# A change to a kernel

A Trainium2 kernel in raw Bass. Each change is traced through the code before it is run; then its result is given, and at the end why.

## The inputs

From the reference program:

~~~python
D_MODEL = 1024
BATCH = 1
SEQ = 512
DEPTH = 2
SSM_GROUP = 16
N_GROUPS = D_MODEL // SSM_GROUP
SSM_STATE = 64
N_HEADS = 16
HEAD_DIM = D_MODEL // N_HEADS
ATTN_DIM = N_HEADS * HEAD_DIM
D_FF = 4 * D_MODEL
Q_BLOCK = 128
N_A_LAYERS = DEPTH // 2
N_B_LAYERS = DEPTH - N_A_LAYERS
RMS_EPS = 1e-6
DT_MIN = 1e-3
DT_MAX = 1e-1
DEPTH_2 = 1
MEM_LEN = 256
DIFF_HEADS = 8
DIFF_HEAD_DIM = 64
DIFF_V_DIM = 2 * DIFF_HEAD_DIM
DIFF_QK_WIDTH = DIFF_HEADS * 2 * DIFF_HEAD_DIM
DIFF_WIDTH = DIFF_HEADS * DIFF_V_DIM
CONV_WIDTH = D_MODEL
CONV_K = 3
MEM_HEADS = 4
MEM_HEAD_DIM = 256
MEM_WIDTH = MEM_HEADS * MEM_HEAD_DIM
N_BRANCH = 3
D_FF_2 = 4 * D_MODEL
NORM_EPS = 1e-6
MASK_VALUE = -1e30
SPLIT_SIZES = (DIFF_QK_WIDTH, DIFF_QK_WIDTH, DIFF_WIDTH, 3 * CONV_WIDTH, MEM_WIDTH, N_BRANCH * D_MODEL)
SPLIT_POINTS = tuple(int(v) for v in np.cumsum(SPLIT_SIZES)[:-1])
PROJ_WIDTH = int(sum(SPLIT_SIZES))
_drawn_inputs = setup_inputs
def setup_inputs(seed=0):
    out = dict(first_inputs(seed))
    for name, value in second_inputs(seed + 1).items():
        if name != "x":
            out[name + "_2"] = value
    return out
def setup_inputs(seed=0):
    import zlib
    import numpy as np
    out = dict(_drawn_inputs(seed))
    spreads = {}
    factors = {'ssm_a_re': 64.0,
     'norm_mem_g_2': 8.0,
     'q_norm_g_2': 6.577,
     'k_norm_g_2': 6.163,
     'lam_k1_2': 2.997,
     'lam_q2_2': 24.141,
     'lam_k2_2': 64.0,
     'subln_g_2': 11.855,
     'mq_norm_g_2': 8.0,
     'mk_norm_g_2': 8.0,
     'norm_mlp_g_2': 3.802}
    for name, (base, spread) in spreads.items():
        noise = np.random.default_rng([zlib.crc32(name.encode()), seed]).standard_normal(out[name].shape)
        drawn = base * np.exp(spread * noise) if base else spread * noise
        out[name] = __import__('jax').numpy.asarray(drawn.astype(out[name].dtype))
    for name, factor in factors.items():
        out[name] = (out[name] * factor).astype(out[name].dtype)
    return out
~~~

## The kernel

This version passes the check below. Parts that the changes do not touch are left out, as marked.

~~~python
import math
from contextlib import ExitStack
import numpy as np
import concourse.bass as bass
from concourse import mybir
F32 = mybir.dt.float32
F32R = mybir.dt.float32r
BF16 = mybir.dt.bfloat16
ACT = mybir.ActivationFunctionType
ALU = mybir.AluOpType
AX = mybir.AxisListType
P = 128
D = 1024
L = 512
KC = D // P
TB = L // P
DFF = 4 * D
QUARTERS = DFF // D
# ... lines 19 to 31 left out
HD = 64
# ... lines 33 to 36 left out
STAGES = [("glu", 16)]
# ... lines 38 to 45 left out
FIRST, COUNT, NSLAB = {}, dict(STAGES), 0
for _n, _c in STAGES:
# ... lines 48 to 53 stand in the diff
E_OFF = [P * n * (n + 1) // 2 for n in range(TB)]
PERS = [D, 256, 128]
LAM_INIT = 0.8 - 0.6 * math.exp(-0.3 * 0)
class Slab:
# ... lines 58 to 64 stand in the diff
        return n if self.it is None else self.it * (16 * self.body // RAW) + n
    def chunk(self, per=1):
        n = self.idx // per
        return n if self.it is None else self.it * (self.body // per) + n
# ... lines 69 to 71 left out
class Counts:
    def __init__(self):
        self.n, self.it, self.per = {}, None, {}
    def up(self, sem, by=1):
        self.n[sem] = self.n.get(sem, 0) + by
        return self.now(sem)
    def now(self, sem, d=0):
        n = self.n.get(sem, 0) + d
        return n if self.it is None or not self.per.get(sem) else self.it * self.per[sem] + n
def loop(eng, cnt, times, per):
    before = {s: cnt.n.get(s, 0) for s in per}
    with eng.Fori(0, times) as it:
        cnt.it, cnt.per = it, per
        yield it
        cnt.it, cnt.per = None, {}
# ... lines 87 to 89 left out
def slabs(eng, cnt, name, per, body=4, peel=0):
    first, count = FIRST[name], COUNT[name]
    if first + count == NSLAB:
        peel = count // body
    for s in range(min(peel * body, count)):
        yield Slab(first + s, s, None, 0)
    turns = count // body - peel
    if count % body or turns < 2:
        for s in range(peel * body, count):
            yield Slab(first + s, s, None, 0)
        return
    for it in loop(eng, cnt, turns, per):
        for s in range(body):
            yield Slab(first + peel * body + s, peel * body + s, it, body)
def two_blocks(nc, a):
    ctx = ExitStack()
    base = 16512
    KB = 1024
    def at(name, off, shape, dt=F32):
        return nc.alloc_sbuf_tensor_at(name, [P] + list(shape), dt, offset=base + off)
    R = at("resid", 0, [KC, L])
    raw = at("w_raw", 16 * KB, [RAW, D])
    WH = at("w_hi", 32 * KB, [2, D], F32R)
    WL = at("w_lo", 40 * KB, [2, D], F32R)
# ... lines 114 to 116 left out
    P1, P2, P3, P4 = (64 + 32 * i for i in range(4))
    XH, XL = at("x_hi", P1 * KB, [KC, L], F32R), at("x_lo", (P1 + 16) * KB, [KC, L], F32R)
# ... lines 119 to 124 stand in the diff
    F_E = [at("fox_e0", (P4 + 16) * KB, [NE]), at("fox_e1", (P4 + 2) * KB, [NE])]
    F_PH, F_PL = at("fox_ph", (P4 + 21) * KB, [NE], F32R), at("fox_pl", (P4 + 26) * KB, [NE], F32R)
    FQA, FQB = at("fox_qa", 48 * KB, [2, L], F32R), at("fox_qb", 52 * KB, [2, L], F32R)
    FKA, FKB = at("fox_ka", 56 * KB, [2, L], F32R), at("fox_kb", 60 * KB, [2, L], F32R)
# ... lines 129 to 131 left out
    FROW = [HD, 0]
# ... lines 133 to 151 left out
    S = ss("ssm_s", G * NK * 4, [G, NK])
# ... lines 153 to 180 left out
    def sm(name, shape, dt=F32):
        nonlocal so
        n = int(np.prod(shape)) * 4
        n += -n % 32
        so += n
# ... lines 186 to 192 stand in the diff
    onesd = onesr[:].bitcast(F32)
    ones_build = RB[:, P:3 * P].rearrange("p (i n) -> p i n", i=2)
# ... lines 195 to 204 left out
    mx, sums, rs = sm("mx", [2, TB]), sm("sums", [2, TB]), sm("rs", [2, TB])
# ... lines 206 to 221 left out
    with ctx:
        LIN = [pb("lin0"), pb("lin1")]
        SCP = ctx.enter_context(nc.psum_tensor("sc", [P, 2 * 512], F32))
        SC = [SCP[:, 0:512], SCP[:, 512:1024], pb("sc2")]
        CS = [SC[0][:, 0:P], SC[2][:, 0:2 * P], SC[0][:, P:L], SC[1][:]]
        BANKS = ((3,), (2, 0), (1,))
# ... lines 228 to 233 stand in the diff
        TW = SCP[:].rearrange("p (g j c) -> p g j c", g=GB, j=CH)
        for i, n in enumerate("fr fi var rms".split()):
# ... lines 236 to 239 left out
        MB_OF = [TR[0], TR[1], TR[2], TR[2], SC[2], TR[2], SC[0], TR[0]]
        WB = (LIN[0], LIN[1], TR[0], TR[1], SC[2], TR[2], SC[0], SC[1])
        EARLY = {FIRST[n] + 2 + i: i for n in ('glu', 'fox_o',) for i in range(2)}
        def slot(sl):
            if sl.it is None and sl.at in EARLY:
                i = EARLY[sl.at]
# ... lines 246 to 257 stand in the diff
        s_out = sem("out_written")
        s_ss, s_ms, s_v, s_rt = sem("sumsq_ready"), sem("meansq_ready"), sem("var_ready"), sem("root_ready")
        s_sig, s_sq, s_tp = sem("sig_ready"), sem("square_ready"), sem("transposed")
        s_const = sem("consts_ready")
        s_sqh, s_aux = sem("square_hi"), sem("head_mean_read")
        s_pad, s_rows, s_frow = sem("fox_padded"), sem("f_rows"), [sem(f"f_ready{par}") for par in range(2)]
        s_qk, s_vt = sem("fox_qk_ready"), sem("fox_v_ready")
        s_dup, s_fold, s_sum = sem("fox_copies"), sem("fox_folded"), sem("fox_summed")
        s_sc, s_mx, s_e, s_p = sem("scores_done"), sem("max_ready"), sem("exp_ready"), sem("probs_ready")
        s_ph, s_pl, s_o, s_oh = sem("probs_hi"), sem("probs_lo"), sem("attn_out"), sem("attn_hi")
# ... lines 268 to 294 left out
        def _(sp):
            def load(slot, slab, full):
                sp.dma_start(raw[:, slot, :], a["w"][bass.ds(slab, 1), :, :].rearrange("a p n -> (a p) n")).then_inc(full, 16)
# ... lines 298 to 350 left out
            def loads(first, last):
                with sp.Fori(first // RAW, last // RAW) as it:
                    for s in range(RAW):
                        sp.wait_ge(s_lo, it * RAW + (s + 1 - RAW))
                        load(s, it * RAW + s, s_raw[s])
            def forget_rows(pair, par):
                h, f = 2 * pair + par, FROW[par]
                if pair:
                    sp.wait_ge(s_sc, 3 * (h - 1))
                else:
                    sp.wait_ge(s_pad, 1)
# ... lines 362 to 383 stand in the diff
            c = Counts()
            def linear(sl, xh, xl, cols=L, mid=None, ready=None, mid_at=3):
                wh, wl, bank = slot(sl)
                pe.wait_ge(s_lo, sl.done())
# ... lines 388 to 390 left out
                for k in range(KC):
                    if ready is not None:
                        pe.wait_ge(s_x, ready(k))
# ... lines 394 to 410 left out
            def stage(name, xh, xl, cols=L, ready=None, norm=False, mid=None, mid_at=3):
                first = ready is not None
                second = None
                for sl in slabs(pe, c, name, {}, peel=int(first)):
                    if second is not None:
                        linear(sl, xh, xl, cols, second, None, 2)
                    else:
                        linear(sl, xh, xl, cols, mid if first else None, ready if first else None, mid_at)
                    second = mean_square if first and norm else None
                    first = False
            mem_at = [0]
            def memory(n):
                for i in range(mem_at[0], mem_at[0] + n):
                    slab, k = divmod(i, KC)
                    pair, half = divmod(slab, 2)
                    bank = MB_OF[pair]
# ... lines 427 to 526 left out
            def glu_part(sl, chunks_of):
# ... lines 528 to 534 left out
                if chunks_of[-1] == KC - 1:
                    last.then_inc(s_used, 1)
            pe.wait_ge(s_z, 3)
            memory(16)
            for part in (range(0, KC // 2), range(KC // 2, KC - 2), range(KC - 2, KC)):
                for i in range(2):
                    glu_part(Slab(FIRST["glu"] + i, i, None, 0), part)
# ... lines 542 to 560 stand in the diff
                    pe.wait_ge(s_x, x_seen)
                    for b in range(blocks):
# ... lines 563 to 565 left out
                for sl in slabs(pe, c, name, {s_x: 4}, peel=1):
# ... lines 567 to 570 left out
                    if behind is not None and before is None:
                        behind()
# ... lines 573 to 579 stand in the diff
            forget_ready = chunks(2 * KC, 2)
            pe.wait_ge(s_lo, forget.done())
# ... lines 582 to 587 left out
            last.then_inc(s_used, 1)
# ... lines 589 to 599 left out
            def causal_transposes(E):
                for qb in (q for bank in BANKS for q in bank):
                    off = E_OFF[qb]
                    pe.wait_ge(s_p, c.up(s_p))
                    for kb in range(qb + 1):
                        bank, o, _ = prob_place(kb)
# ... lines 606 to 619 left out
            def fox_scores(h):
                pair, par = h // 2, h % 2
# ... lines 622 to 854 left out
            stage("merge_o", QH, QL, ready=chunks())
            mlp("mlp3")
# ... lines 857 to 869 stand in the diff
            def f32(ap):
                return ap.bitcast(F32)
            def hi(dst, src, scale=1.0):
                nc.scalar.activation(dst, src, ACT.Copy, scale=scale).then_inc(s_h, 1)
            def root(y, ms, per=D, ready=s_ms):
                act.wait_ge(ready, c.up(ready))
# ... lines 876 to 977 left out
            def row(t, n):
                return t[:, bass.ds(n, 1), :].rearrange("p a t -> p (a t)") if not isinstance(n, int) else t[:, n, :]
# ... lines 980 to 982 left out
            for sl in slabs(act, c, "glu", {s_t: 2}, peel=1):
                split_hi(sl)
                if sl.idx % 2:
                    n = sl.chunk(2)
                    act.wait_ge(s_used, sl.done())
                    nc.scalar.activation(SQ[:].rearrange("p (b i j) -> p j i b", i=SI, j=CH),
# ... lines 989 to 1006 stand in the diff
                            for g, dst in next_gain:
                                hi(row(dst, n), row(R, n), gain(g, n))
                            if squares:
                                nc.scalar.activation(row(XQ, n), row(R, n), ACT.Square).then_inc(s_xq, 1)
                                nc.scalar.activation(row(XQG, n), row(R, n), ACT.Square, scale=gain("final", n)).then_inc(s_xq, 1)
# ... lines 1012 to 1110 left out
            root(PSQ[:], TR[1][:])
            def squares(src, i=0):
# ... lines 1113 to 1119 stand in the diff
            def qk_hi(i):
                act.wait_ge(s_t, c.up(s_t))
# ... lines 1122 to 1143 left out
            def mem_queries(before_last):
                def group_his(g):
                    for i in range(2 * g, 2 * g + 2):
                        act.wait_ge(s_t, c.up(s_t))
                        hi(KH[:, i, :], MBUF[i % 4][:])
                for n in range(KC):
                    if n == KC - 1:
                        before_last()
                    if n % 2:
                        act.wait_ge(s_ms, c.up(s_ms))
# ... lines 1154 to 1160 stand in the diff
                root_and_half_square(ACC[:], AUX[:], T2[:], 2 * P)
                group_his(KC // 2 - 1)
            def dif_out(n):
                act.wait_ge(s_t, c.up(s_t))
                hi(QH[:, n, :], T[:])
            for h in range(DH):
                conv = [Slab(FIRST["conv"] + 3 * h + i, 3 * h + i, None, 0) for i in range(3)]
# ... lines 1168 to 1178 left out
                act.wait_ge(s_t, c.up(s_t))
                hi(KH[:, h, :], CY[:, h, :])
                act.wait_ge(s_o, c.up(s_o))
                nc.scalar.activation(HSQH[:], TR[0][:], ACT.Square).then_inc(s_sqh, 1)
                nc.scalar.activation(SQ[:], TR[0][:], ACT.Square).then_inc(s_sqh, 1)
                nc.scalar.activation(T[:], TR[0][:], ACT.Copy).then_inc(s_oh, 1)
            root_and_half_square(ACC[:], AUX[:], T2[:], 2 * HD)
# ... lines 1186 to 1192 stand in the diff
                    for h in range(MH):
                        act.dma_start(KR[:, 2 * h:2 * h + 2, :].rearrange("p j m -> p (j m)"), a["kv"][h]).then_inc(s_kvr, 16)
# ... lines 1195 to 1245 left out
            for h in range(MH):
                split_hi(Slab(FIRST["mem_g"] + 2 * h, 2 * h, None, 0))
                act.wait_ge(s_tp, c.up(s_tp))
                for kb in range(MB):
                    nc.scalar.activation(M_PH[:, kb, :], TR[kb][:], ACT.Copy).then_inc(s_ph, 1)
                if h + 1 < MH:
                    mem_exps()
                split_hi(Slab(FIRST["mem_g"] + 2 * h + 1, 2 * h + 1, None, 0))
# ... lines 1254 to 1260 stand in the diff
                split_hi(Slab(FIRST["mem_o"] + n, n, None, 0))
# ... lines 1262 to 1266 left out
        def _(dve):
            c = Counts()
            TT, STT, TS = nc.vector.tensor_tensor, nc.vector.scalar_tensor_tensor, nc.vector.tensor_scalar
            def after(ins):
                ins.then_inc(s_step, 1)
# ... lines 1272 to 1279 stand in the diff
                if sl.it is None and sl.at + 2 == FIRST["fox_f"]:
                    after(low)
                    packed = [t[:, b, :].rearrange("p (k c) -> p k c", c=P)[:, :, 2 * HEADS:3 * HEADS] for t in (WH, WL)]
# ... lines 1283 to 1289 stand in the diff
                STT(out=dst, in0=src, scalar=scale, in1=f32(h), op0=ALU.mult, op1=ALU.subtract).then_inc(ready, 1)
                c.up(ready)
            def row(t, n):
                return t[:, bass.ds(n, 1), :].rearrange("p a t -> p (a t)") if not isinstance(n, int) else t[:, n, :]
# ... lines 1294 to 1296 left out
            def split_read():
                dve.wait_ge(s_x, c.now(s_x))
# ... lines 1299 to 1441 left out
            for sl in slabs(dve, c, "glu", {s_sig: 2, s_t: 2, s_h: 2, s_x: 2}, peel=1):
# ... lines 1443 to 1447 left out
                else:
# ... lines 1449 to 1451 left out
                    TT(T[:], VAL[:], SQ[:], ALU.mult).then_inc(s_evac, 1)
                    dve.wait_ge(s_evac, sl.done())
                    TT(row(R, n), row(R, n), T[:], ALU.add).then_inc(s_t, 1)
                    split_lo(sl)
# ... lines 1456 to 1483 stand in the diff
                            if not ends:
                                split_lo(sl)
                            if last and next_gain:
                                dve.wait_ge(s_evac, sl.done())
                                for g, h, l in next_gain:
# ... lines 1489 to 1495 stand in the diff
                    dve.wait_ge(s_used, sl.done())
                    TT((T, T2)[sl.idx % 2][:, 0:cols], LIN[sl.at % 2][:, 0:cols], rb, ALU.mult).then_inc(s_evac, 1)
# ... lines 1498 to 1616 left out
            def residual(name, g, together=0):
                def added(sl):
                    n = sl.chunk()
                    dve.wait_ge(s_used, sl.done())
                    TT(row(R, n), row(R, n), slot(sl)[2][:], ALU.add).then_inc(s_evac, 1)
# ... lines 1622 to 1654 left out
            STT(out=SQ[:], in0=ACC[:], scalar=EPS, in1=PSQ[:], op0=ALU.mult, op1=ALU.add).then_inc(s_xcomb, 1)
            split_lo(Slab(FIRST["dif_q"], 0, None, 0))
            inv_root(RB[:], AUX[:], T2[:], EPS * EPS)
            resid_root = c.up(s_rt)
# ... lines 1659 to 1670 stand in the diff
            def query_keys(before_last):
                first = FIRST["dif_q"]
# ... lines 1673 to 1728 left out
            for h in range(DH):
                conv = [Slab(FIRST["conv"] + 3 * h + i, 3 * h + i, None, 0) for i in range(3)]
# ... lines 1731 to 1900 left out
        def _(pool):
            c = Counts()
            g_ = nc.gpsimd
            def after(ins):
                ins.then_inc(s_pstep, 1)
                pool.wait_ge(s_pstep, c.up(s_pstep))
# ... lines 1907 to 1959 left out
            def square_sum(src, n, cols=L, sq=PSQ):
                if isinstance(n, int) and n == 0:
                    after(g_.tensor_tensor(ACC[:, 0:cols], src, src, ALU.mult))
                else:
                    after(g_.tensor_tensor(sq[:, 0:cols], src, src, ALU.mult))
                    after(g_.tensor_tensor(ACC[:, 0:cols], ACC[:, 0:cols], sq[:, 0:cols], ALU.add))
            for n in range(KC):
# ... lines 1967 to 1985 stand in the diff
                    after(g_.tensor_tensor(total[:], squares[:, 0, :] if n == 1 else total[:], squares[:, n, :], ALU.add))
            pool.sem_inc(s_xsum, 1)
            def square_lo(hi):
                pool.wait_ge(s_sqh, c.up(s_sqh, 2))
                g_.tensor_tensor(SQL[:], SQ[:], hi[:].bitcast(F32), ALU.subtract).then_inc(s_sq, 1)
# ... lines 1991 to 1996 left out
            pool.sem_inc(s_ss, 1)
# ... lines 1998 to 2003 stand in the diff
    from concourse.bass_utils import run_bass_kernel_spmd
    x = {k: np.asarray(v) for k, v in inputs.items()}
    nc = bacc.Bacc("TRN2", target_bir_lowering=False, num_devices=1)
    def cols(w):
# ... lines 2008 to 2016 stand in the diff
    forget = np.zeros((D, P), np.float32)
    forget[:, 0:HEADS] = kvf[:, 2 * D:]
    forget[:, 2 * HEADS:3 * HEADS] = kvf[:, 2 * D:]
# ... lines 2020 to 2032 stand in the diff
    bg = x["b_gate_2"][0]
    vecs = dict(mlp0=x["mlp_norm"][0], mix1=x["mix_norm"][1], kv=x["kv_norm"], mlp1=x["mlp_norm"][1],
# ... lines 2035 to 2073 left out
~~~

## The check

Each version is built for the chip and then run in the instruction-level simulator with its race detector on. The run must end, and the outputs must be finite and agree with the reference within bounds. A version can fail by a data race, a semaphore race, a deadlock, NaN or inf, wrong values, a read of memory that it has not written, or a refusal by the build. The simulator fills memory that was never written with NaN and refuses most reads of bytes that still belong to an earlier tile.

## Change 1, to the kernel above

~~~diff
--- before.py
+++ after.py
@@ -48,6 +48,45 @@
     FIRST[_n] = NSLAB
     NSLAB += _c
 RAW = 4
+RUNS = [["mlp1.down0"], ["mlp1.down1"], ["mlp1.down2"], ["mlp2.down0"], ["mlp2.down1"], ["mlp2.down2"],
+        ["mlp3.down0"], ["mlp3.down1"], ["mlp3.down2", "mlp3.down3"]]
+PRODS = 7
+HALVES = 4
+class Run:
+    def __init__(self, stages):
+        self.stages = stages
+        self.first = FIRST[stages[0]]
+        self.pairs = len(stages) * KC // 2
+        self.n = self.pairs * PRODS
+        self.last = self.first + 2 * self.pairs
+        self.exits = self.last < NSLAB
+        self.quarter = [int(stages[p // (KC // 2)][-1]) for p in range(self.pairs)]
+    def half(self, g):
+        return (2 * (self.first % 2) + g) % HALVES
+RUN_AT, RUN_BEFORE, RUN_OF = {}, {}, {}
+_forms = _prods = _sums = 0
+for _r in (Run(_s) for _s in RUNS):
+    _r.forms, _r.prods, _r.sums = _forms, _prods, _sums
+    _forms += _r.n + (2 if _r.exits else 0)
+    _prods += _r.n
+    _sums += 4 * _r.pairs
+    for _n in _r.stages:
+        RUN_OF[_n] = _r
+    RUN_AT[_r.first], RUN_BEFORE[_r.first - 2] = _r, _r
+def pair_slab(at):
+    for r in RUN_AT.values():
+        if r.first <= at < r.last:
+            return r, (at - r.first) // 2, (at - r.first) % 2
+    return None
+ORD, _k = {}, 0
+for _at in range(NSLAB):
+    ORD[_at] = _k
+    _k += pair_slab(_at) is None
+ORD.update({_at: _at for _at in range(-2, 0)})
+CLASSIC = _k
+SUM_OF = {2: 3, 3: 1, 4: 2, 5: 4}
+T2_, T1_, N3_, N4_, B21_, B22_, B11_ = range(PRODS)
+MOVING = [B11_, B21_, T2_, T1_, N3_, B22_, N4_]
 MEM_SLABS, MEM_PAIRS, MEM_ROWS = 16, 8, 4
 VECS = ["mlp0", "mix1", "kv", "mlp1", "final", "mix_2", "memg", "mlp_2", "cw0", "cw1", "cw2", "bg0", "bg1", "bg2"]
 COLS = ["bf", "qg", "kg", "sub", "mq0", "mq1", "mk0", "mk1", "sgn"]
@@ -58,7 +97,7 @@
     def __init__(self, at, idx, it, body):
         self.at, self.idx, self.it, self.body = at, idx, it, body
     def done(self, d=0):
-        n = self.at + d + 1
+        n = ORD[self.at] + d + 1
         return n if self.it is None else self.it * self.body + n
     def raw_full(self, d=0):
         n = 16 * ((self.at + d) // RAW + 1)
@@ -119,6 +158,14 @@
     AH, AL = at("a_hi", P2 * KB, [KC, L], F32R), at("a_lo", (P2 + 16) * KB, [KC, L], F32R)
     QH, QL = at("q_hi", P3 * KB, [KC, L], F32R), at("q_lo", (P3 + 16) * KB, [KC, L], F32R)
     KH, KL = at("k_hi", P4 * KB, [KC, L], F32R), at("k_lo", (P4 + 16) * KB, [KC, L], F32R)
+    HB_HI = [at(f"hid_hi{i}", off * KB, [PRODS, KC // 2, L // 2], F32R) for i, off in enumerate((96, 152))]
+    HB_LO0 = at("hid_lo0", 124 * KB, [PRODS, KC // 2, L // 2], F32R)
+    HB_LO1A, HB_LO1B = at("hid_lo1a", 48 * KB, [4, KC // 2, L // 2], F32R), at("hid_lo1b", 180 * KB, [3, KC // 2, L // 2], F32R)
+    H3H, H3L = at("hid3_hi", 152 * KB, [KC, L], F32R), at("hid3_lo", 168 * KB, [KC, L], F32R)
+    def hid_hi(q, f):
+        return HB_HI[q % 2][:, f]
+    def hid_lo(q, f):
+        return HB_LO0[:, f] if q % 2 == 0 else HB_LO1A[:, f] if f < 4 else HB_LO1B[:, f - 4]
     VH2, VL2 = at("v2_hi", P2 * KB, [TB, D], F32R), at("v2_lo", (P2 + 16) * KB, [TB, D], F32R)
     NE = TB * (TB + 1) // 2 * P
     FV = at("fox_v", (P4 + 8) * KB, [2, TB, 2, P], F32R)
@@ -186,7 +233,8 @@
         assert so <= lim, (name, so, lim)
         return at(name, so - n, shape, dt)
     RB = sm("rms", [L])
-    T, T2, SQ, ACC, PSQ = (sm(n, [L]) for n in ("t", "t2", "sq", "acc", "psq"))
+    T, TSQ, APS = sm("t", [L]), sm("t2_sq", [4, L // 2]), sm("acc_psq", [4, L // 2])
+    T2, SQ, ACC, PSQ = (t[:, 2 * i:2 * i + 2, :].rearrange("p a t -> p (a t)") for t in (TSQ, APS) for i in range(2))
     VAL = at("val", (P2 + 28) * KB, [L])
     ident = sm("ident", [P])
     onesr, bo64 = sm("ones", [P], F32R), sm("ones64", [P], F32R)
@@ -228,6 +276,8 @@
         TRP = ctx.enter_context(nc.psum_tensor("tr", [P, 2 * 512], F32))
         TR = [TRP[:, 0:512], TRP[:, 512:1024], pb("tr2")]
         AUX = TR[2]
+        PBANK = [[t[:, 0:L // 2] for t in SC], [t[:, 0:L // 2] for t in TR]]
+        BANK_OF = [0, 2, 0, 1, 0, 1, 0]
         MS = [SC[qb // 2][:, qb % 2 * ML:(qb % 2 + 1) * ML] for qb in range(TB)]
         MO = (SC[2], TR[2])
         XTP, YTP = (LIN[i][:].rearrange("p (j g) -> p j g", j=CH) for i in range(2))
@@ -246,12 +296,26 @@
                 return WH34[:, i, :], WL34[:, i, :], SC[i]
             b = sl.at % 2
             return WH[:, b, :], WL[:, b, :], LIN[b]
+        def half_slot(t, h, n=1):
+            return t[:, h // 2, h % 2 * L:(h % 2 + n) * L]
+        def form_src(r, g):
+            p, j = divmod(g, PRODS)
+            a_, b_ = (r.first + 2 * p) % RAW, (r.first + 2 * p + 1) % RAW
+            lo_, hi_ = slice(0, L), slice(L, D)
+            return [raw[:, a_, lo_], raw[:, a_, hi_], raw[:, a_, lo_], T[:], raw[:, b_, lo_], raw[:, a_, hi_], raw[:, b_, hi_]][j]
+        def exit_src(r, x):
+            n = r.last + x // 2
+            return raw[:, n % RAW, x % 2 * L:(x % 2 + 1) * L]
+        def raw_count(n):
+            return 16 * (n // RAW + 1)
         def sem(name):
             return ctx.enter_context(nc.semaphore(name))
         s_raw = [sem(f"raw_full{i}") for i in range(RAW)]
         s_hi, s_lo = sem("w_hi_done"), sem("w_lo_done")
         s_used, s_evac = sem("slab_used"), sem("slab_evac")
         s_x, s_hid = sem("x_ready"), sem("hid_ready")
+        s_prod, s_ev, s_fhi, s_flo, s_wsum = (sem(n) for n in ("product_done", "product_added", "form_hi", "form_lo", "form_sums"))
+        s_hsq, s_hsum = sem("hid_squared"), sem("hid_sums_ready")
         s_t, s_h = sem("t_ready"), sem("h_ready")
         s_step, s_astep, s_pstep = sem("dve_step"), sem("act_step"), sem("pool_step")
         s_in = [sem(f"in{i}") for i in range(7)]
@@ -362,22 +426,36 @@
                     sp.wait_ge(s_rows, 1)
                 for r, (dst, src) in enumerate(((FQB, FPH), (FQB, FPL), (FKB, FNH), (FKB, FNL))):
                     sp.dma_start(dst[f + r:f + r + 1, par, :].bitcast(F32), src[h:h + 1, :].bitcast(F32)).then_inc(s_frow[par], 16)
+            def released(n):
+                of = pair_slab(n)
+                if of is None:
+                    sp.wait_ge(s_lo, ORD[n] + 1)
+                else:
+                    r, p, second = of
+                    sp.wait_ge(s_flo, r.forms + PRODS * p + 6 + second)
             qkv0 = FIRST["fox_qkv"]
             first, last = (qkv0 + 6) // RAW * RAW, -(-(qkv0 + 30) // RAW) * RAW
-            loads(RAW, first)
+            loads(RAW, FIRST["mlp1.up0"])
+            for n in range(FIRST["mlp1.up0"], first):
+                released(n - RAW)
+                load(n % RAW, n, s_raw[n % RAW])
             for n in range(first, last):
-                sp.wait_ge(s_lo, n - RAW + 1)
+                released(n - RAW)
                 load(n % RAW, n, s_raw[n % RAW])
                 pair, j = divmod(n - qkv0 - 6, 3)
                 if 0 <= pair < HEADS // 2 and j < 2:
                     forget_rows(pair, j)
-            loads(last, NSLAB // RAW * RAW)
-            for n in range(NSLAB // RAW * RAW, NSLAB):
-                sp.wait_ge(s_lo, n - RAW + 1)
-                load(n % RAW, n, s_raw[n % RAW])
-            for n in range(KC):
-                sp.wait_ge(s_evac, NSLAB - KC + n + 1)
-                sp.dma_start(a["out"][:, n, :], R[:, n, :]).then_inc(s_out, 16)
+            def unrolled(first, last):
+                for n in range(first, last):
+                    released(n - RAW)
+                    load(n % RAW, n, s_raw[n % RAW])
+            unrolled(last, NSLAB)
+            end = RUN_OF["mlp3.down3"]
+            for p in range(KC // 2):
+                done = end.prods + PRODS * (end.pairs - KC // 2 + p)
+                for n, count in ((p, 6), (p + KC // 2, 7)):
+                    sp.wait_ge(s_ev, done + count)
+                    sp.dma_start(a["out"][:, n, :], R[:, n, :]).then_inc(s_out, 16)
             sp.wait_ge(s_out, 16 * KC)
         @block.tensor
         def _(pe):
@@ -542,19 +620,49 @@
             for sl in slabs(pe, c, "glu", {}, peel=1):
                 if sl.idx >= 2 or sl.it is not None:
                     linear(sl, QH, QL)
+            hid_at = [0]
+            def products(r):
+                for g in range(r.n):
+                    p, j = divmod(g, PRODS)
+                    q = r.quarter[p]
+                    if g % (PRODS * KC // 2) == 0:
+                        pe.wait_ge(s_hid, hid_at[0] + hid_seen(q))
+                    pe.wait_ge(s_flo, r.forms + g + 1)
+                    if j == 0:
+                        if r.prods or p >= 2:
+                            pe.wait_ge(s_ev, r.prods + PRODS * max(p - 1, 0))
+                    elif j in (2, 4, 5, 6):
+                        pe.wait_ge(s_ev, r.prods + PRODS * p + (j - 1 if j != 4 else 3))
+                    out, h = PBANK[p % 2][BANK_OF[j]], r.half(g)
+                    wh, wl = half_slot(WH, h), half_slot(WL, h)
+                    xh, xl = hid_hi(q, MOVING[j]), hid_lo(q, MOVING[j])
+                    fresh = j in (0, 1, 3)
+                    for k in range(KC // 2):
+                        w = slice(k * P, (k + 1) * P)
+                        nc.tensor.matmul(out, wh[:, w], xh[:, k, :], start=fresh and k == 0, stop=False, skip_group_check=True)
+                        nc.tensor.matmul(out, wh[:, w], xl[:, k, :], start=False, stop=False, skip_group_check=True)
+                        last = nc.tensor.matmul(out, wl[:, w], xh[:, k, :], start=False, stop=(k == KC // 2 - 1), skip_group_check=True)
+                    last.then_inc(s_prod, 1)
+            def hid_seen(q):
+                return 3 * (KC // 2) * (q + 1)
             def mlp(name):
                 ready = chunks()
-                hid0 = c.now(s_hid)
-                buf = [(AH, AL), (QH, QL)]
                 for part in ("up0", "up1", "down0", "up2", "down1", "up3", "down2", "down3"):
-                    q = int(part[-1])
+                    q, stage_name = int(part[-1]), f"{name}.{part}"
                     if part[:-1] == "up":
-                        stage(f"{name}.{part}", XH, XL, L, ready, True)
+                        stage(stage_name, XH, XL, L, ready, True)
                         ready = None
+                    elif stage_name in RUN_OF:
+                        r = RUN_OF[stage_name]
+                        if r.stages[0] == stage_name:
+                            products(r)
                     else:
-                        pe.wait_ge(s_hid, hid0 + KC * (q + 1))
-                        stage(f"{name}.{part}", *buf[q % 2])
-                c.up(s_hid, KC * QUARTERS)
+                        pe.wait_ge(s_hid, hid_at[0] + hid_seen(q - 1) + KC)
+                        r = RUN_OF[f"{name}.down{q - 1}"]
+                        pe.wait_ge(s_ev, r.prods + r.n - PRODS)
+                        stage(stage_name, H3H, H3L)
+                        pe.wait_ge(s_ev, r.prods + r.n)
+                hid_at[0] += hid_seen(QUARTERS - 1) if f"{name}.down3" in RUN_OF else hid_seen(QUARTERS - 2) + KC
             mlp("mlp1")
             def to_keys(name, xh, xl, cols=L, blocks=TB, first=None, behind=None):
                 def turn(t, x_seen):
@@ -573,7 +681,7 @@
                     before = sl
                     c.up(s_x)
                 def last_turn():
-                    pe.wait_ge(s_evac, FIRST[name] + COUNT[name])
+                    pe.wait_ge(s_evac, ORD[FIRST[name]] + COUNT[name])
                     turn(T2, c.now(s_x, -1))
                 return last_turn
             forget = Slab(FIRST["fox_f"], 0, None, 0)
@@ -857,13 +965,43 @@
         @block.scalar
         def _(act):
             c = Counts()
+            def form_hi(r, g, n=1):
+                p, j = divmod(g, PRODS)
+                h = r.half(g)
+                if j in SUM_OF:
+                    act.wait_ge(s_wsum, r.sums + 4 * p + SUM_OF[j])
+                else:
+                    m = r.first + 2 * p + (j == 6)
+                    act.wait_ge(s_raw[m % RAW], raw_count(m))
+                src = form_src(r, g) if n == 1 else raw[:, (r.first + 2 * p) % RAW, :]
+                nc.scalar.activation(half_slot(WH, h, n), src, ACT.Copy).then_inc(s_fhi, n)
+            def exit_hi(r, x):
+                n = r.last + x // 2
+                act.wait_ge(s_raw[n % RAW], raw_count(n))
+                nc.scalar.activation(half_slot(WH, r.half(r.n + x)), exit_src(r, x), ACT.Copy).then_inc(s_hi if x % 2 else s_fhi, 1)
             def split_hi(sl):
                 if sl.at + 2 >= NSLAB or sl.it is None and sl.at + 2 in EARLY: return
+                if sl.it is None and sl.at in RUN_BEFORE:
+                    act.wait_ge(s_used, sl.done())
+                    form_hi(RUN_BEFORE[sl.at], 0, 2)
+                    return
+                if sl.it is None and sl.at + 1 in RUN_AT:
+                    act.wait_ge(s_used, sl.done())
+                    for g in (2, 3):
+                        form_hi(RUN_AT[sl.at + 1], g)
+                    return
                 b, r = (sl.at + 2) % 2, (sl.at + 2) % RAW
                 act.wait_ge(s_raw[r], sl.raw_full(2))
                 if sl.at >= 0:
                     act.wait_ge(s_used, sl.done())
                 nc.scalar.activation(WH[:, b, :], raw[:, r, :], ACT.Copy).then_inc(s_hi, 1)
+            def forms_hi(r):
+                for g in range(r.n):
+                    act.wait_ge(s_prod, r.prods + g + 1)
+                    if g + HALVES < r.n:
+                        form_hi(r, g + HALVES)
+                    elif r.exits:
+                        exit_hi(r, g + HALVES - r.n)
             def early_hi(n):
                 act.wait_ge(s_raw[n % RAW], 16 * (n // RAW + 1))
                 nc.scalar.activation(WH34[:, EARLY[n], :], raw[:, n % RAW, :], ACT.Copy).then_inc(s_hi, 1)
@@ -989,18 +1127,34 @@
                                          slot(sl)[2][:].rearrange("p (j i b) -> p j i b", j=CH, i=SI), ACT.Sigmoid).then_inc(s_sig, 1)
                     act.wait_ge(s_t, c.up(s_t))
                     hi(row(XH, n), row(R, n), gain("mlp0", n))
+            def hid_square(t, sl):
+                act.wait_ge(s_evac, sl.done())
+                nc.scalar.activation(t, t, ACT.Square).then_inc(s_hsq, 1)
+                act.wait_ge(s_hsq, c.up(s_hsq))
             def mlp(name, next_gain, squares=False):
-                buf = (AH, QH)
                 for part in ("up0", "up1", "down0", "up2", "down1", "up3", "down2", "down3"):
-                    q = int(part[-1])
-                    up = part[:-1] == "up"
-                    for sl in slabs(act, c, f"{name}.{part}", {s_t: 4} if up else {}, peel=int(part == "up0")):
+                    q, stage_name = int(part[-1]), f"{name}.{part}"
+                    up, paired = part[:-1] == "up", f"{name}.down{q}" in RUN_OF
+                    if not up and paired:
+                        if RUN_OF[stage_name].stages[0] == stage_name:
+                            forms_hi(RUN_OF[stage_name])
+                        continue
+                    for sl in slabs(act, c, stage_name, {}, peel=2):
+                        i = sl.idx // 2
                         split_hi(sl)
                         if part == "up0" and sl.idx == 0:
                             root(RB[:], AUX[:])
                         if up:
-                            act.wait_ge(s_t, c.up(s_t))
-                            hi(row(buf[q % 2], sl.chunk()), T2[:])
+                            t = (T2, SQ)[sl.idx % 2][:]
+                            hid_square(t, sl)
+                            if not paired:
+                                hi(H3H[:, sl.idx, :], t)
+                            elif sl.idx % 2 == 0:
+                                hi(hid_hi(q, B11_)[:, i, :], T2[:, 0:L // 2], -1.0)
+                            else:
+                                hi(HB_HI[q % 2][:, B21_:B22_ + 1, i, :], TSQ[:, 2:4, :], -1.0)
+                                act.wait_ge(s_hsum, c.up(s_hsum))
+                                hi(HB_HI[q % 2][:, 0:4, i, :], APS[:])
                         elif q == QUARTERS - 1 and next_gain:
                             act.wait_ge(s_evac, sl.done())
                             n = sl.chunk()
@@ -1113,7 +1267,7 @@
                 nc.scalar.activation((SQH, SQH2)[i][:], src[:], ACT.Square).then_inc(s_sqh, 1)
                 nc.scalar.activation((SQ, SQ2)[i][:], src[:], ACT.Square).then_inc(s_sqh, 1)
             def qk_squares(i):
-                act.wait_ge(s_evac, FIRST["dif_q"] + i + 1)
+                act.wait_ge(s_evac, ORD[FIRST["dif_q"]] + i + 1)
                 squares(MBUF[i % 4], i % 2)
             def qk_root(i):
                 root_and_half_square(ACC[:], (AUX, TR[0])[i % 2][:], T2[:], D)
@@ -1154,7 +1308,7 @@
                     elif n:
                         root_and_half_square(ACC[:], (TR[0], AUX)[(n // 2 - 1) % 2][:], T2[:], 2 * P)
                     split_hi(Slab(FIRST["mem_q"] + n, n, None, 0))
-                    act.wait_ge(s_evac, FIRST["mem_q"] + n + 1)
+                    act.wait_ge(s_evac, ORD[FIRST["mem_q"]] + n + 1)
                     squares(MBUF[n % 4])
                     if n and n % 2 == 0:
                         group_his(n // 2 - 1)
@@ -1186,7 +1340,7 @@
             dif_out(DH - 1)
             def memory_in(i):
                 if i == 0:
-                    act.wait_ge(s_evac, FIRST["conv"] + COUNT["conv"])
+                    act.wait_ge(s_evac, ORD[FIRST["conv"]] + COUNT["conv"])
                     act.wait_ge(s_o, c.now(s_o))
                     act.wait_ge(s_mst, 16 * MEM_PAIRS)
                     act.dma_start(MX[:], a["mem"]).then_inc(s_memin, 16)
@@ -1254,7 +1408,7 @@
                 for j in range(2):
                     act.wait_ge(s_o, c.up(s_o))
                     nc.scalar.activation(KH[:, 2 * h + j, :], MO[j][:], ACT.Copy).then_inc(s_oh, 1)
-            act.wait_ge(s_evac, FIRST["mem_g"] + COUNT["mem_g"])
+            act.wait_ge(s_evac, ORD[FIRST["mem_g"]] + COUNT["mem_g"])
             for n in range(KC):
                 nc.scalar.activation(MG[n][:], MG[n][:], ACT.Sigmoid, bias=gain("bg2", n)).then_inc(s_sig, 1)
             for n in range(KC):
@@ -1272,8 +1426,49 @@
                 dve.wait_ge(s_step, c.up(s_step))
             def f32(ap):
                 return ap.bitcast(F32)
+            def form_lo(r, g, n=1):
+                h = r.half(g)
+                dve.wait_ge(s_fhi, r.forms + g + n)
+                src = form_src(r, g) if n == 1 else raw[:, (r.first + 2 * (g // PRODS)) % RAW, :]
+                TT(half_slot(WL, h, n), src, f32(half_slot(WH, h, n)), ALU.subtract).then_inc(s_flo, n)
+            def exit_lo(r, x):
+                h = r.half(r.n + x)
+                if x % 2:
+                    dve.wait_ge(s_hi, ORD[r.last + x // 2] + 1)
+                else:
+                    dve.wait_ge(s_fhi, r.forms + r.n + x // 2 + 1)
+                TT(half_slot(WL, h), exit_src(r, x), f32(half_slot(WH, h)), ALU.subtract).then_inc(s_lo if x % 2 else s_flo, 1)
+            def added(r, g):
+                p, j = divmod(g, PRODS)
+                dve.wait_ge(s_prod, r.prods + g + 1)
+                dve.wait_ge(s_ev, r.prods + g)
+                bank = PBANK[p % 2][BANK_OF[j]]
+                n, half, op = ((0, 0, ALU.subtract), (0, 0, ALU.subtract), (0, 1, ALU.subtract), (1, 1, ALU.add),
+                               (1, 1, ALU.add), (0, 1, ALU.subtract), (1, 0, ALU.add))[j]
+                out = R[:, p % (KC // 2) + n * KC // 2, half * L // 2:(half + 1) * L // 2]
+                TT(out, out, bank, op).then_inc(s_ev, 1)
+            def adds(r, left=None):
+                for g in range(r.n):
+                    added(r, g)
+                    if g + HALVES - 1 < r.n:
+                        form_lo(r, g + HALVES - 1)
+                    elif r.exits and g == r.n - 3:
+                        exit_lo(r, 0)
+                        exit_lo(r, 1)
+                    elif r.exits and g == r.n - 1:
+                        exit_lo(r, 2)
+                        exit_lo(r, 3)
+                    if g == 1 and left is not None:
+                        left()
             def split_lo(sl):
                 if sl.at + 2 >= NSLAB or sl.it is None and sl.at + 2 in EARLY: return
+                if sl.it is None and sl.at in RUN_BEFORE:
+                    form_lo(RUN_BEFORE[sl.at], 0, 2)
+                    return
+                if sl.it is None and sl.at + 1 in RUN_AT:
+                    for g in (2, 3):
+                        form_lo(RUN_AT[sl.at + 1], g)
+                    return
                 b, r = (sl.at + 2) % 2, (sl.at + 2) % RAW
                 dve.wait_ge(s_hi, sl.done(2))
                 low = TT(WL[:, b, :], raw[:, r, :], f32(WH[:, b, :]), ALU.subtract)
@@ -1283,7 +1478,7 @@
                     low = nc.vector.tensor_copy(packed[0], packed[1])
                 low.then_inc(s_lo, 1)
             def early_lo(n):
-                dve.wait_ge(s_hi, n + 1)
+                dve.wait_ge(s_hi, ORD[n] + 1)
                 TT(WL34[:, EARLY[n], :], raw[:, n % RAW, :], f32(WH34[:, EARLY[n], :]), ALU.subtract).then_inc(s_lo, 1)
             def lo(dst, src, h, ready, scale=1.0):
                 dve.wait_ge(s_h, c.up(s_h))
@@ -1456,28 +1651,51 @@
                     dve.wait_ge(s_t, c.up(s_t))
                     lo(row(XL, n), row(R, n), row(XH, n), s_x, gain("mlp0", n))
             def mlp(name, next_gain):
-                hid = ((AH, AL), (QH, QL))
+                left = None
                 for part in ("up0", "up1", "down0", "up2", "down1", "up3", "down2", "down3"):
-                    q = int(part[-1])
-                    up = part[:-1] == "up"
+                    q, stage_name = int(part[-1]), f"{name}.{part}"
+                    up, paired = part[:-1] == "up", f"{name}.down{q}" in RUN_OF
                     last = q == QUARTERS - 1
-                    for sl in slabs(dve, c, f"{name}.{part}", {s_t: 4, s_h: 4, s_hid: 4} if up else {s_h: 4 * len(next_gain), s_x: 4 * len(next_gain)} if last else {}, peel=2 if last and not up and next_gain else int(part == "up0")):
+                    if not up and paired:
+                        if RUN_OF[stage_name].stages[0] == stage_name:
+                            adds(RUN_OF[stage_name], left)
+                            left = None
+                        continue
+                    for sl in slabs(dve, c, stage_name, {}, peel=2):
                         dve.wait_ge(s_used, sl.done())
-                        n = sl.chunk()
+                        n, i = sl.idx, sl.idx // 2
                         if up:
                             first = part == "up0" and sl.idx == 0
                             if first:
                                 split_lo(sl)
                                 inv_rms(RB[:], AUX[:])
-                            TT(T[:], LIN[sl.at % 2][:], RB[:], ALU.mult).then_inc(s_evac, 1)
-                            dve.wait_ge(s_evac, sl.done())
-                            STT(out=T2[:], in0=T[:], scalar=0.0, in1=T[:], op0=ALU.max, op1=ALU.mult).then_inc(s_t, 1)
+                            t = (T2, SQ)[sl.idx % 2][:]
+                            STT(out=t, in0=LIN[sl.at % 2][:], scalar=0.0, in1=RB[:], op0=ALU.max, op1=ALU.mult).then_inc(s_evac, 1)
                             if not first:
                                 split_lo(sl)
-                            dve.wait_ge(s_t, c.up(s_t))
-                            h, l = hid[q % 2]
-                            lo(row(l, n), T2[:], row(h, n), s_hid)
+                            if left is not None:
+                                left()
+                                left = None
+                            if not paired:
+                                c.up(s_hsq)
+                                lo(H3L[:, n, :], t, H3H[:, n, :], s_hid)
+                            elif n % 2 == 0:
+                                lo(hid_lo(q, B11_)[:, i, :], T2[:, 0:L // 2], hid_hi(q, B11_)[:, i, :], s_hid, -1.0)
+                            else:
+                                dve.wait_ge(s_hsq, c.up(s_hsq, 2))
+                                b12 = TSQ[:, 1, :]
+                                after(TT(APS[:, T1_:N3_ + 1, :], b12.unsqueeze(1).to_broadcast([P, 2, L // 2]),
+                                         TSQ[:, 0:4:3, :], ALU.subtract))
+                                after(TT(APS[:, T2_, :], TSQ[:, 3, :], APS[:, T1_, :], ALU.subtract))
+                                TT(APS[:, N4_, :], TSQ[:, 2, :], APS[:, T2_, :], ALU.subtract).then_inc(s_hsum, 1)
+                                low = HB_LO0[:, B21_:B22_ + 1, i, :] if q % 2 == 0 else HB_LO1B[:, 0:2, i, :]
+                                lo(low, TSQ[:, 2:4, :], HB_HI[q % 2][:, B21_:B22_ + 1, i, :], s_hid, -1.0)
+                                def left(q=q, i=i):
+                                    lo((HB_LO0, HB_LO1A)[q % 2][:, 0:4, i, :], APS[:], HB_HI[q % 2][:, 0:4, i, :], s_hid)
                         else:
+                            if sl.idx == 0:
+                                r = RUN_OF[f"{name}.down{q - 1}"]
+                                dve.wait_ge(s_ev, r.prods + r.n)
                             dve.wait_ge(s_evac, sl.done(-1))
                             TT(row(R, n), row(R, n), LIN[sl.at % 2][:], ALU.add).then_inc(s_evac, 1)
                             ends = last and next_gain and sl.idx == KC - 1
@@ -1489,7 +1707,8 @@
                                     lo(row(l, n), row(R, n), row(h, n), s_x, gain(g, n))
                             if ends:
                                 split_lo(sl)
-                dve.wait_ge(s_evac, FIRST[name + ".down3"] + KC)
+                if f"{name}.down3" not in RUN_OF:
+                    dve.wait_ge(s_evac, ORD[FIRST[name + ".down3"]] + KC)
             mlp("mlp1", (("mix1", XH, XL), ("kv", AH, AL)))
             def keys(name, rb, h, l, cols=L, blocks=TB, behind=None):
                 for sl in slabs(dve, c, name, {s_h: 4, s_x: 4}, peel=int(behind is not None)):
@@ -1659,12 +1878,12 @@
             def norm_resid(n):
                 STT(out=R[:, n, :], in0=R[:, n, :], scalar=gain("final", n), in1=PSQ[:], op0=ALU.mult, op1=ALU.mult).then_inc(s_rnorm, 1)
             def query_evac(slab, buf):
-                dve.wait_ge(s_used, slab + 1)
+                dve.wait_ge(s_used, ORD[slab] + 1)
                 split_read()
                 TT(buf[:], LIN[slab % 2][:], RB[:], ALU.mult).then_inc(s_evac, 1)
             def query_norm(ms, bufs, gains, per, slab):
                 minus_inv_rms(ACC[:], ms[:], L, per)
-                dve.wait_ge(s_evac, slab + 1)
+                dve.wait_ge(s_evac, ORD[slab] + 1)
                 for b, g in zip(bufs, gains):
                     STT(out=b[:], in0=b[:], scalar=col[g], in1=ACC[:], op0=ALU.mult, op1=ALU.mult).then_inc(s_t, 1)
                     c.up(s_t)
@@ -1967,19 +2186,48 @@
                 pool.wait_ge(s_t, c.up(s_t))
                 square_sum(R[:, n, :], n)
             pool.sem_inc(s_ss, 1)
-            def residual_squares(stage):
+            def residual_squares(stage, between=None):
                 for n in range(KC):
-                    pool.wait_ge(s_evac, FIRST[stage] + n + 1)
+                    pool.wait_ge(s_evac, ORD[FIRST[stage]] + n + 1)
                     square_sum(R[:, n, :], n)
+                    if n == 1 and between is not None:
+                        between()
                 pool.sem_inc(s_ss, 1)
-            for t in (FQB, FKB):
-                after(g_.memset(t[:].bitcast(F32), 0.0))
-            for par in range(2):
+            def fox_pad():
                 for t in (FQB, FKB):
-                    after(g_.memset(t[FROW[par]:FROW[par] + 4, par, :].bitcast(F32), 1.0))
-            pool.sem_inc(s_pad, 1)
-            residual_squares("mlp1.down3")
+                    after(g_.memset(t[:].bitcast(F32), 0.0))
+                for par in range(2):
+                    for t in (FQB, FKB):
+                        after(g_.memset(t[FROW[par]:FROW[par] + 4, par, :].bitcast(F32), 1.0))
+                pool.sem_inc(s_pad, 1)
+            def form_sums(r):
+                for p in range(r.pairs):
+                    a_, b_ = (r.first + 2 * p) % RAW, (r.first + 2 * p + 1) % RAW
+                    w11, w12, w21, w22 = raw[:, a_, 0:L], raw[:, a_, L:D], raw[:, b_, 0:L], raw[:, b_, L:D]
+                    f0 = r.forms + PRODS * p
+                    for m in (r.first + 2 * p, r.first + 2 * p + 1):
+                        pool.wait_ge(s_raw[m % RAW], raw_count(m))
+                    if p:
+                        pool.wait_ge(s_flo, f0 - PRODS + 4)
+                    n0 = r.sums + 4 * p
+                    g_.tensor_tensor(T[:], w21, w22, ALU.add).then_inc(s_wsum, 1)
+                    pool.wait_ge(s_wsum, n0 + 1)
+                    g_.tensor_tensor(w21, w11, w21, ALU.add).then_inc(s_wsum, 1)
+                    pool.wait_ge(s_wsum, n0 + 2)
+                    pool.wait_ge(s_flo, f0 + 1)
+                    g_.tensor_tensor(w11, T[:], w11, ALU.add).then_inc(s_wsum, 1)
+                    pool.wait_ge(s_wsum, n0 + 3)
+                    pool.wait_ge(s_flo, f0 + 2)
+                    g_.tensor_tensor(w12, w11, w12, ALU.add).then_inc(s_wsum, 1)
+            def mlp_sums(name):
+                for q in range(QUARTERS):
+                    r = RUN_OF.get(f"{name}.down{q}")
+                    if r is not None and r.stages[0] == f"{name}.down{q}":
+                        form_sums(r)
+            mlp_sums("mlp1")
+            residual_squares("mlp1.down3", fox_pad)
             residual_squares("fox_o")
+            mlp_sums("mlp2")
             for n in range(1, KC):
                 pool.wait_ge(s_xq, 2 * (n + 1))
                 for total, squares in ((PSQ, XQG), (ACC, XQ)):
@@ -1998,6 +2246,7 @@
             for n in range(COUNT["mem_q"]):
                 square_lo(SQH)
             residual_squares("merge_o")
+            mlp_sums("mlp3")
 TWO_PI = (6.28125, float(np.float32(0.0019350051879882812)), float(np.float32(2 * math.pi - 6.28125 - 0.0019350051879882812)))
 def kernel(**inputs):
     import concourse.bacc as bacc
@@ -2008,9 +2257,13 @@
         return w.reshape(KC, P, -1, P).transpose(2, 1, 0, 3).reshape(-1, P, D)
     def weave(*parts):
         return np.stack(parts, axis=1).reshape(-1, P, D)
-    def mlp(w1, w2):
+    paired = [n for i in range(KC // 2) for n in (i, i + KC // 2)]
+    def mlp(name, w1, w2):
         up, down = cols(w1), [cols(w2[q * D:(q + 1) * D]) for q in range(QUARTERS)]
         ups = [up[q * KC:(q + 1) * KC] for q in range(QUARTERS)]
+        for q in range(QUARTERS):
+            if f"{name}.down{q}" in RUN_OF:
+                ups[q], down[q] = ups[q][paired], down[q][paired]
         return [ups[0], ups[1], down[0], ups[2], down[1], ups[3], down[2], down[3]]
     glu = cols(x["ssm_w_glu"][0])
     kvf = x["w_kvf"]
@@ -2020,13 +2273,13 @@
     win = cols(x["w_in_2"][0])
     part = [win[i * KC:(i + 1) * KC] for i in range(10)]
     w = np.concatenate(
-        [weave(glu[0:KC], glu[KC:])] + mlp(x["mlp_w1"][0], x["mlp_w2"][0])
+        [weave(glu[0:KC], glu[KC:])] + mlp("mlp1", x["mlp_w1"][0], x["mlp_w2"][0])
         + [cols(forget), weave(cols(x["attn_wq"][0]), cols(kvf[:, 0:D]), cols(kvf[:, D:2 * D])), cols(x["attn_wo"][0])]
-        + mlp(x["mlp_w1"][1], x["mlp_w2"][1])
+        + mlp("mlp2", x["mlp_w1"][1], x["mlp_w2"][1])
         + [part[0], part[1], part[2], weave(part[3], part[5], part[4]), weave(part[7], cols(x["w_attn_o_2"][0])),
            weave(part[8], cols(x["w_conv_o_2"][0])), part[6],
            part[9], cols(x["w_mem_o_2"][0]), cols(x["w_o_2"][0])]
-        + mlp(x["w_mlp_in_2"][0], x["w_mlp_out_2"][0]))
+        + mlp("mlp3", x["w_mlp_in_2"][0], x["w_mlp_out_2"][0]))
     assert w.shape[0] == NSLAB
     def feat(v):
         return v.reshape(KC, P).T
~~~

### Trace

1. Hunks in order.
   - The globals add `Run`, `ORD`, `SUM_OF` and `MOVING`. `RUNS` holds 9 runs, `PRODS = 7` and `HALVES = 4`.
   - `Slab.done` now counts through `ORD`.
   - The SBUF hunk adds `hid_hi0` at 96 KB, `hid_lo0` at 124, `hid_hi1` at 152, `hid_lo1a` at 48, `hid_lo1b` at 180, and `hid3_*` at 152 and 168. T2/SQ and ACC/PSQ become views of `TSQ` and `APS`.
   - The PSUM hunk makes `PBANK` from half banks of SC and TR.
   - The helpers are `half_slot`, `form_src`, `exit_src` and `raw_count`. The new semaphores are s_prod, s_ev, s_fhi, s_flo, s_wsum, s_hsq and s_hsum.
   - SP gets `released`, unrolled loads and output stores on s_ev.
   - PE gets `products`.
   - ACT gets `form_hi`, `exit_hi`, `forms_hi` and hidden squares.
   - DVE gets `form_lo`, `exit_lo`, `added`, `adds` and the hidden sums with a deferred `left`.
   - Pool gets `form_sums`, and `fox_pad` moves later.
   - The host reorders slabs by `paired`.

2. Arithmetic. Treat A = [-w11, -w12; w21, w22].
   - j0 is w11·(-B11) = P1 and j1 is w12·(-B21) = P2. Both are subtracted from row n, low tokens, which gives w11B11 + w12B21.
   - j2 adds S2T2 on bank 0, and it is subtracted from row n, high tokens.
   - j3 is S1T1 on bank 1, added to row n+4, high.
   - j4 is (w11+w21)(B12-B22), accumulated on bank 0 and added to n+4, high.
   - j5 is (w12+S2)(-B22) on bank 1, subtracted from n, high.
   - j6 is w22·N4 on bank 0, added to n+4, low.
   - With `APS` = T2, T1, N3, N4 this is the Winograd form with consistent signs. The values are right if every operand arrives in time.

3. SBUF overlap.
   - One `hid_*` of 7·4·256·4 bytes is 28 KB, so the regions are 96–124, 124–152, 152–180, 48–64 and 180–192.
   - Does `fox_pad` clobber `hid_lo1a` through FQB (52 KB) and FKB (60 KB)? It now runs after `pool.wait_ge(s_evac, ORD[FIRST["mlp1.down3"]] + n + 1)` with n = 1, after down1 has been consumed.
   - `hid3` at 152 is rewritten in up3, after `forms_hi` has waited for `r.prods + 28` of down1.

4. PSUM. Banks 0 and 2 of a pair are opened by j0 and j1, and bank 1 by j3 (`fresh = j in (0, 1, 3)`). j2 onto bank 0 waits `s_ev` ≥ 7p+1, so the DVE has read P1. j4 waits 3, j5 waits 4 and j6 waits 5. Each touches a bank after its last add. For j3 the bank is different from those being read.

5. Pool sums. T of pair p is rewritten after `pool.wait_ge(s_flo, f0 - PRODS + 4)`, meaning that form 3 of the previous pair has been read. w11 is overwritten after `f0 + 1` and w12 after `f0 + 2`. Everything here depends on s_flo equalling the number of distinct forms whose low part is done.

6. The s_flo count for the first run (mlp1.down0, forms base 0, r.n = 28).
   - In `split_lo` at slab first-2, `form_lo(RUN_BEFORE[sl.at], 0, 2)` brings s_flo to 2.
   - At slab first-1, `for g in (2, 3): form_lo(RUN_AT[sl.at + 1], g)` brings s_flo to 4. That call is reached, since up1 with `peel=2` unrolls all 8 slabs and `if not first: split_lo(sl)` runs.
   - Then `adds` at g = 0 executes `added`, after which `if g + HALVES - 1 < r.n: form_lo(r, g + HALVES - 1)` gives 0+4-1 = 3.
   - Does another line skip g = 0? None in `adds`; the condition 3 < 28 holds. Form 3 is therefore made low twice, and s_flo becomes 5 with only forms 0 to 3 present.

7. Is the rest aligned with a lag of three? g = 1 makes form 4, and g = 24 makes form 27. The exits at g = 25 and 27 make halves 28 to 31. The ACT starts its own loop at `form_hi(r, g + HALVES)`, form 4, with forms 0 to 3 done before it, so it has no duplicate. The DVE total is 4 + 25 = 29 forms against 28, and 31 with exits against 30. The base `_forms += _r.n + (2 if _r.exits else 0)` uses 30.

8. Consequences in run one.
   - PE product 3 waits `s_flo` ≥ 4, which is met before `adds` starts, and j = 3 has no s_ev wait of its own. Product 2's wait for `s_ev` ≥ 1 covers only `added(0)`, which increments before the second `form_lo(r, 3)`. So the DVE writes WL half `r.half(3)` while product 3's matmuls may read it. Nothing orders the pair.
   - That duplicate also reads T. The Pool needs only s_flo ≥ 4 to overwrite T with pair 1's `w21 + w22`, which is a second unordered pair, and one that can put a wrong low part in place.
   - Product 7 needs s_flo ≥ 8. That is met once form 6 is low; form 7 is the ninth increment. The last s_ev wait was 5, from `added(4)`, which precedes `form_lo(7)`. PE can read WL while form 7 is being written.

9. Later runs drift further. In run two the base is 30 but s_flo already stands at 31, and each run adds one more. By mlp3 all form waits are several forms early. SP's `released` also passes early, so a DMA may refill a raw slot that ACT, DVE or Pool still reads.

10. Could it hang instead? Extra counts only release waits sooner. s_fhi, s_prod and s_ev are counted exactly, so no wait becomes unreachable. s_flo has a single incrementing engine, so there are no competing incrementers.

11. Other spots. The deferred `left` of up1 runs in `adds(down0)` at g = 1, before down1 needs s_hid 24. For mlp3, up3's `left` comes at g = 1, before product 28 needs 136. `then_inc(s_fhi, 2)` on a compute instruction departs from the Trainium skill's overview constraint that compute semaphores increment by 1. No printed build check on it is visible.

12. Weighing. The duplicated low split of form 3 occurs on every schedule. Its first effect is an unordered DVE write of WL against PE's product 3, together with a T read against Pool's write. Wrong values could follow, but the race detector should meet the unordered accesses first, in mlp1.down0. The forecast is a data race.

Verdict before the run: it fails with a data race (chance of passing: 5 in 100).

### Result

The version failed with a data race.

~~~text
RaceCondition: Single-core race (core 0)
READ(t_141) without proper synchronization with prior op WRITE(t_141) which is Pool instruction #80, but this READ is only synchronized with Pool instructions through #78.
Prior Instruction I-21729 :  PL TensorTensor wait:S[form_lo]>=4 out=[dt.float32@t_141_set:[[512, 128], [1, 512]]] in=[dt.float32@w_raw_50_set+3072:[[4096, 128], [1, 512]], dt.float32@w_raw_50_set+3584:[[4096, 128], [1, 512]]] op=AluOpType.add  update:S[form_sums]++1
Current Instruction I-16993 : DVE TensorTensor wait:S[form_hi]>=4 out=[dt.float32r@w_lo_52_set+1536:[[2048, 128], [1, 512]]] in=[dt.float32@t_141_set:[[512, 128], [1, 512]], dt.float32@w_hi_51_set+1536:[[2048, 128], [1, 512]]] op=AluOpType.subtract  update:S[form_lo]++1
~~~

## Trying a fix

Step 6's second `form_lo(r, 3)` at g = 0 of `adds` is instruction I-16993, waiting form_hi 4. Its read of T is unordered against Pool's I-21729, which waits form_lo 4, as step 8 names. The repair must make form 3 low once, so `adds` skips g = 0.

~~~diff
--- before.py
+++ after.py
@@ -1451,5 +1451,5 @@
                 for g in range(r.n):
                     added(r, g)
-                    if g + HALVES - 1 < r.n:
+                    if 0 < g < r.n - HALVES + 1:
                         form_lo(r, g + HALVES - 1)
                     elif r.exits and g == r.n - 3:
~~~

The low parts of forms 0 to 3 come from `split_lo`, and g = 1 to 24 add forms 4 to 27, so a run with exits raises s_flo by 30, as `_forms` expects. Form 4 still follows product 0, so no slot is taken early and no wait becomes unreachable. The risk left is a fault hidden behind this one, in later runs, in the Pool's buffers or in left-out lines; the printed counts agree, which favours a pass. Chance of passing: 85 in 100.

The patched version passed the check.

The pass confirms that the surplus `form_lo` call at g = 0 was the fault. It tests all the hunks together, so none is proven alone, and the patched version was not run on a chip. The patch cures the fault: every form still has its low part made, once, and no wait is added. Dropping form 3 from the DVE's `for g in (2, 3)` in `split_lo` would be another place to mend; that version was not run.

## Why change 1 failed

The rule, from the code, is that one form_lo count stands for one distinct form, or for one of the two exit halves that `exit_lo` counts there: PE, Pool and SP all take a count as proof that the forms up to it are finished with their sources and present in WL. Before the change, `split_lo` made the low part of one slab per call and raised s_lo once for it. It returned at once for the slabs in `EARLY`, which `early_lo` makes, so the two did not repeat each other's work.

A chip would be harmed too (not run). By the Trainium skill's overview the engines run in parallel unless a semaphore orders them. DVE could subtract pair 0's high part from pair 1's sum, or rewrite WL under the matmul.

The trace in hindsight. The forecast was right. Step 6 decided it ("Form 3 is therefore made low twice"), and step 8 named the reported pair of accesses. Its WL pair with product 3 is not in the message, but follows from the same duplicate. The early release of product 7 follows from the surplus count.

Step 9 overreaches in "all form waits are several forms early": only waits on form_lo drift, by six on entering mlp3's first run, while waits on form_hi stay exact, as step 10 says.

The patched version settles, for this check only, the doubts on PSUM order, SBUF overlap, the signs and `then_inc(s_fhi, 2)`. All faults in steps 8 and 9 stem from the one duplicate and are absent there.

To carry over. When a pipelined loop takes over from a prologue that prepared its first items, write out which item each of the first trips prepares and compare the total semaphore increments with the base used by the next run. A repeated item can touch buffers that were already released, and its extra increment shifts every later wait on that count.
